# A change to a kernel

A Trainium2 kernel in raw Bass. Each change is traced through the code before it is run; then its result is given, and at the end why.

## The inputs

From the reference program:

~~~python
D_MODEL = 1024
BATCH = 1
SEQ = 1024
DEPTH = 2
GRID_W = 64
CTX_LEN = 256
EPS = 1e-6
NEG = -1e30
Q_BLOCK = 128
ROPE_DIM = 64
ROPE_THETA = 10000.0
A_HEADS = 8
A_KV_HEADS = 2
A_HEAD_DIM = ROPE_DIM
A_WINDOW = 128
B_HEADS = 4
B_HEAD_DIM = ROPE_DIM
C_HEADS = 4
C_Q_RANK = 256
C_KV_RANK = 128
C_NOPE_DIM = 128
C_ROPE_DIM = ROPE_DIM
C_V_DIM = 128
D_HEADS = 8
D_HEAD_DIM = 64
D_WIN_ROWS = 8
D_WIN_COLS = 16
MIX_EVEN = A_HEADS * A_HEAD_DIM + B_HEADS * 2 * B_HEAD_DIM
MIX_ODD = C_HEADS * C_V_DIM + D_HEADS * D_HEAD_DIM
EVEN_SPLITS = (A_HEADS * A_HEAD_DIM, A_KV_HEADS * A_HEAD_DIM, A_KV_HEADS * A_HEAD_DIM, B_HEADS * 2 * B_HEAD_DIM, B_HEADS * 2 * B_HEAD_DIM, B_HEADS * 2 * B_HEAD_DIM, MIX_EVEN)
ODD_SPLITS = (C_Q_RANK, C_KV_RANK, C_ROPE_DIM, D_HEADS * D_HEAD_DIM, D_HEADS * D_HEAD_DIM, D_HEADS * D_HEAD_DIM, MIX_ODD)
IN_EVEN = sum(EVEN_SPLITS)
IN_ODD = sum(ODD_SPLITS)
DEPTH_2 = 1
PLE_DIM = 256
HEAD_DIM = 64
ATTN_WIDTH = D_MODEL // 2
SSM_GROUP = 16
def setup_inputs(seed=0):
    out = dict(first_inputs(seed))
    for name, value in second_inputs(seed + 1).items():
        if name != "x":
            out[name + "_2"] = value
    return out
def setup_inputs(seed=0):
    import zlib
    import numpy as np
    out = dict(_drawn_inputs(seed))
    spreads = {}
    factors = {'ev_norm_g': 8.0,
     'ev_b_ada': 3.395,
     'ev_a_sink': 8.0,
     'ev_b_lambda': 8.0,
     'ev_b_subln_g': 8.0,
     'od_norm_g': 8.0,
     'od_b_ada': 4.978,
     'od_c_q_norm_g': 8.0,
     'od_c_kv_norm_g': 8.0,
     'od_d_rpb': 8.0,
     'final_norm_g': 3.056,
     'mix_norm_2': 8.0,
     'q_norm_2': 8.0,
     'k_norm_2': 8.0,
     'lambda_re_2': 64.0,
     'lambda_im_2': 55.016,
     'log_dt_2': 57.976,
     'b_re_2': 64.0,
     'b_im_2': 64.0,
     'c_re_2': 64.0,
     'c_im_2': 64.0,
     'b_glu_2': 40.836,
     'ple_norm_2': 64.0,
     'p_2': 2.893,
     'w_ple_gate_2': 4.329,
     'w_ple_proj_2': 2.895}
    for name, (base, spread) in spreads.items():
        noise = np.random.default_rng([zlib.crc32(name.encode()), seed]).standard_normal(out[name].shape)
        drawn = base * np.exp(spread * noise) if base else spread * noise
        out[name] = jnp.asarray(drawn.astype(out[name].dtype))
    for name, factor in factors.items():
        out[name] = (out[name] * factor).astype(out[name].dtype)
    return out
~~~

## The kernel

This version passes the check below. Parts that the changes do not touch are left out, as marked.

~~~python
import math
from contextlib import ExitStack
import numpy as np
import concourse.bass as bass
from concourse import mybir
F32 = mybir.dt.float32
ACT = mybir.ActivationFunctionType
ALU = mybir.AluOpType
AX_X = mybir.AxisListType.X
P = 128
D = 1024
KC = D // P
S = 1024
# ... lines 14 to 17 left out
MASKED = -3e30
# ... lines 19 to 26 left out
def shape_constants():
# ... lines 28 to 39 left out
    mult = dilated_multiplicity(delta)
# ... lines 41 to 47 left out
    add = lambda ok: np.where(ok, 0.0, MASKED)
# ... lines 49 to 61 left out
class Ring:
    def __init__(self, tensor, banks, full, drained):
        self.tensor, self.banks, self.full, self.drained = tensor, banks, full, drained
        self.side, self.count, self.total = [], [], {"act": 0, "dve": 0}
# ... lines 66 to 70 left out
    def bank(self, f):
        return self.tensor[:, self.banks[f % len(self.banks)], :]
    def wait_free(self, eng, f):
        if f >= len(self.banks):
            self.wait_drained(eng, f - len(self.banks))
    def wait_full(self, eng, f):
        eng.wait_ge(self.full, f + 1)
    def wait_drained(self, eng, f):
        eng.wait_ge(self.drained[self.side[f]], self.count[f])
    def written(self, ins):
        ins.then_inc(self.full, 1)
    def consumed(self, ins, f):
        ins.then_inc(self.drained[self.side[f]], 1)
def build(nc, io, out):
    x, ctx_in = io["x"][0], io["ctx"][0]
    ctx = ExitStack()
    with ctx:
# ... lines 88 to 107 left out
        RQ = sb("RQ", 16384)
        RW = sb("RW", 2 * 4096)
        RP = sb("RP", 7168)
        RX = sb("RX", 3 * 1024)
        RS = sb("RS", 4 * 512)
        ident = sb("ident", P)
        select = sb("select", 2 * P)
        cond = sb("cond", KC * 32)
# ... lines 116 to 119 left out
        small = sb("small", 344)
        YR = sb("YR", 2 * 512)
# ... lines 122 to 129 left out
        main = Ring(psum, [0, 1, 2, 3, 4], sem("main_full"), {"act": sem("main_read_act"), "dve": sem("main_read_dve")})
        turn = Ring(psum, [5, 6], sem("turn_full"), {"act": sem("turn_read_act"), "dve": sem("turn_read_dve")})
# ... lines 132 to 137 left out
        s_const = sem("const_loaded")
# ... lines 139 to 141 left out
        s_act = sem("act_step")
        s_cond = sem("cond_ready")
# ... lines 144 to 195 left out
        s_lam_in = sem("lambda_sums_ready")
        s_lam = sem("lambda_exponentials_ready")
# ... lines 198 to 215 left out
        sink = cols(8)
        diff_norm = cols(40)
        lam = cols(4)
# ... lines 219 to 272 left out
        def plan_groups(tiles, gain, modulated, by_columns=False):
# ... lines 274 to 276 left out
                g = {"tiles": tiles[at:at + n], "first": xn_count[0] + at, "after": None, "gain": gain, "mod": modulated,
                     "j": 1 if tiles[at] >= NT else 0, "by_columns": by_columns, "fills": [None] * KC, "planned": 0, "side": None}
# ... lines 279 to 281 left out
        def planned(schedule):
            at = {}
            for place, g, n in schedule:
                at.setdefault(place, []).extend((g, k) for k in range(g["planned"], g["planned"] + n))
                g["planned"] += n
            return at
# ... lines 288 to 291 left out
                    xn_group.extend(g["fills"][-1] for _ in g["tiles"])
        def plan_norm(tiles, gain, modulated):
            gs = plan_groups(tiles, gain, modulated)
            jobs = planned([(0, gs[0], KC)])[0]
            number_turns(jobs)
            r = {"kind": "norm", "tiles": [{"t": t, "x": new_x(), "rq": new_rms(), "xn": xn_count[0] + i}
                                           for i, t in enumerate(tiles)], "groups": gs, "jobs": jobs}
# ... lines 299 to 303 left out
        def plan_proj(src, k, ncols, kind, tiles, dst, side="dve", turns=0, lhs=None, gain=None, y=None, turned_by=None,
                      back=False, hooks=None, jobs={}, needs={}):
            n = new_weights(src, k, ncols)
            r = {"kind": kind, "w": n, "dst": dst, "turns": turns, "lhs": lhs or "h", "gain": gain, "y": y, "tiles": [],
                 "back": back}
# ... lines 309 to 322 left out
                r["tiles"].append(j)
# ... lines 324 to 345 left out
        def plan_pairs(kind, pairs, scale, asides=()):
            todo = list(asides)
            for at, u in enumerate(pairs):
# ... lines 349 to 364 left out
                for c in range(n):
                    side = "act" if c % 2 or (n == 3 and c == 2) or kind == "diff" else "dve"
# ... lines 367 to 405 left out
                pairs[-1]["back"] = main.new("dve")
            assert not todo
            return {"kind": kind, "pairs": pairs, "scale": scale, "asides": list(asides)}
# ... lines 409 to 414 stand in the diff
                r["tiles"].append({"t": t, "m": [None, None], "x": new_x(), "xn": xn_count[0] + i, "rq": new_rms(),
                                   "rq2": new_rms() if kind == "final" else None, "at": i, "turned": None})
            r["embedded"] = {}
# ... lines 418 to 422 left out
                r["tiles"][0]["turned"] = [turn.new("dve"), turn.new("act")]
            for i, c in r["order"]:
                if gated_here and c == 0 and i + 1 < len(tiles):
                    r["tiles"][i + 1]["turned"] = [turn.new("dve"), turn.new("act")]
                r["tiles"][i]["m"][c] = weights[ws[c]]["last"] = main.new("dve")
# ... lines 428 to 438 left out
        for j in (0, 2, 1, 3):
            n = new_weights(kview(ada_w[:, j * 512:(j + 1) * 512]), KC, 512, slot=2 + j)
            even_cols["w"].append(n)
# ... lines 442 to 447 stand in the diff
            jobs = planned([(2, gs[1], 4), (3, gs[1], 4), (4, gs[2], 3), (5, gs[2], 3), (6, gs[2], 2)])
            now = {3: [0], 4: [1], 5: [2, 3], 6: [4, 5], 7: [6], 8: [7], 9: [8]}
            r["tiles"] = [{"t": t, "m": main.new("dve"), "hook": None, "jobs": jobs.get(t, []), "now": now.get(t, []),
                           "needs": {4: gs[1], 8: gs[2]}.get(t)} for t in tiles]
            for j in r["tiles"]:
# ... lines 453 to 455 left out
                    r["tiles"][i]["f"] = turn.new("act")
                    r["tiles"][i]["st"] = new_stage(r["tiles"][i]["f"])
                if j["t"] >= 4:
                    number_turns(j["jobs"])
            weights[n]["last"] = r["tiles"][-1]["m"]
# ... lines 461 to 477 left out
            return local + [{"at": at, "k0": S, "w": L, "add": None}], tiles
# ... lines 479 to 502 left out
        stages += [plan_proj(kview(we[:, 2304 + 512 * j:2816 + 512 * j]), KC, 512, "gate", with_ctx, yT[:, 4 * j:4 * j + 4, :],
                             side="act", turns=4, turned_by="both",
                             y=(y_even, 512 * j), gain=(None, "subln")[j]) for j in range(2)]
        first_group = [((4, 1), 0, 2), ((5, 0), 0, 2), ((5, 1), 0, 2), ((6, 0), 0, 2)]
        stages.append(plan_out(io["ev_w_out"][0], with_ctx, yT, None, x_mid, "gated", 1, True,
                               first_group + [((9, 0), 1, 3), ((8, 1), 1, 3), ((9, 1), 1, 2)]))
        out_even = stages[-1]
        wo = io["od_w_in"][0]
        qnT, knT, vm, kpT = q_view(0, 4, 1024), q_view(4096, 4, 1280), q_view(9216, 10, 512), RQ[:, 14336:15616]
        qpT = RX[:, 0:2048].rearrange("p (a b) -> p a b", a=2)
# ... lines 513 to 520 stand in the diff
        wkvb = io["od_c_w_kvb"][0]
        stages.append(plan_direct(kview(wqb), 2, [192 * h for h in range(4)], S, qnT, rhs="cq"))
        stages.append(plan_proj(kview(wqb), 2, 768, "rope_part", tokens, qpT, turns=2, lhs="cq"))
        stages.append(plan_direct(kview(wkvb), 1, [256 * h for h in range(4)], S + L, knT, rhs="ckv"))
        stages.append(plan_proj(kview(wkvb), 1, 1024, "copy", with_ctx, vm, side="act", lhs="ckv"))
# ... lines 526 to 560 left out
        stages += [plan_proj(kview(wo[:, 1984 + 512 * j:2496 + 512 * j]), KC, 512, "gate", tokens, yT2[:, 4 * j:4 * j + 4, :],
                             side="act", turns=4, turned_by="both", y=(y_odd, 512 * j), back=True) for j in range(2)]
        stages.append(plan_out(io["od_w_out"][0], tokens, yT2, x_mid, x_out, "final", 2, False, first_group))
        out_odd = stages[-1]
        gs = out_odd["groups"]
# ... lines 566 to 616 left out
        gs = stages[-1]["groups"]
        out_mix = stages[-1]
        ple = {"kind": "ple", "w": [], "tiles": []}
# ... lines 620 to 623 left out
        for t in tokens:
            fills = [(main.new("act"), main.new("dve")) for _ in range(2)]
            ple["tiles"].append({"t": t, "m": fills, "x": new_x(), "jobs": [turns_ple.get((t, c), []) for c in range(2)],
                                 "needs": {0: gs[0], 4: gs[1]}.get(t)})
            for jobs in ple["tiles"][-1]["jobs"]:
# ... lines 629 to 645 left out
        temp = RS[:, 1536:2048]
# ... lines 647 to 661 left out
        y_stage_of = [j["st"] for s in stages if s["kind"] == "gate" for j in s["tiles"]]
# ... lines 663 to 666 left out
                    for j in s["tiles"]:
# ... lines 668 to 681 left out
        last_norm = all_stages[1]["tiles"][-1]["xn"]
        gates_even_last = [s for s in all_stages if s["kind"] == "gate"][1]["tiles"][-1]["f"]
# ... lines 684 to 694 left out
            t0, n = g["tiles"][0] * P, len(g["tiles"]) * P
# ... lines 696 to 707 left out
        uT = RQ[:, 4096:8192].rearrange("p (g m) -> p g m", g=32)
# ... lines 709 to 711 left out
        xst = [RQ[:, 12288 + 2048 * i:14336 + 2048 * i].rearrange("p (r m) -> p r m", r=16) for i in range(2)]
        locT = RP[:, 0:4096].rearrange("p (g c) -> p g c", g=32)
        ca8 = [RQ[:, 2048 * i:2048 * i + 2048].rearrange("p (r c) -> p r c", r=16) for i in range(2)]
# ... lines 715 to 761 left out
            for i, j in enumerate(ple["tiles"]):
# ... lines 763 to 767 left out
                sp.wait_ge(s_final[r], 32 * len(range(r, len(ple["tiles"]), 3)))
        @block.gpsimd
        def _(gp):
# ... lines 771 to 784 left out
                    turn.wait_full(gp, out_mix["tiles"][i - 3]["turned"][1])
# ... lines 786 to 794 left out
            for st in stages:
                k = st["kind"]
                if k == "norm":
                    for j in st["tiles"]:
# ... lines 799 to 807 left out
                    for i, name in enumerate(("c_re_2", "c_im_2")):
                        c4 = io[name][0].rearrange("(h r t) c n -> h t r c n", h=2, t=2)
                        for half in range(2):
                            for two in range(2):
                                gp.dma_start(c_ordered[i, half, :, :, two, :], c4[half, two]).then_inc(s_order, 16)
# ... lines 813 to 825 left out
                elif k in PAIRS:
# ... lines 827 to 830 left out
                        gp.wait_ge(s_xn, out_odd["tiles"][-1]["xn"] + 1)
# ... lines 832 to 840 left out
                    def build_tables(hp):
# ... lines 842 to 844 left out
                        gp.wait_ge(s_table, table_step(gp.tensor_scalar(rpb_rows, rpb_rows, HD ** 0.5, None, ALU.mult)))
# ... lines 846 to 856 left out
                    def sink_columns(u):
# ... lines 858 to 862 left out
                        gp.tensor_scalar(slots[:, 2 * (u["at"] % 3):2 * (u["at"] % 3) + 2, u["w"]],
                                         sink[:, 2 * u["hp"]:2 * u["hp"] + 2], 1.0, None, ALU.mult).then_inc(s_sink, 1)
# ... lines 865 to 899 left out
                    for j in st["tiles"]:
# ... lines 901 to 907 left out
                elif k in ("gated", "final", "plain"):
# ... lines 909 to 923 left out
                    ts = st["tiles"]
                    gp.wait_ge(s_xn, ts[0]["xn"])
# ... lines 926 to 942 left out
                    for i, j in enumerate(ts):
# ... lines 944 to 948 left out
                        if i + 2 < len(ts):
                            if i >= 1:
                                gp.wait_ge(s_xn, ts[i - 1]["xn"] + 1)
                            load_x(ts[i + 2], src_of(ts[i + 2]))
                elif k == "ssm":
# ... lines 954 to 961 left out
                    for i in range(8):
                        gp.dma_start(locT[16 * i:16 * i + 16, :, 16 * i:P], toeplitz[:, :, 0:P - 16 * i]).then_inc(s_toeplitz, 16)
                    gp.dma_start(b_glu, io["b_glu_2"][0].rearrange("(a n) -> a n", a=1).broadcast_to([P, 512])).then_inc(s_bglu, 16)
                    turn.wait_full(gp, st["ut"][-1])
                    for i in range(2):
                        gp.dma_start(ca8[i], out_weights[i].rearrange("p (r c) -> p r c", r=16)[:, :, 16:144]).then_inc(s_ca_in, 16)
# ... lines 968 to 980 left out
                    load_y_and_gate(out_mix["tiles"][0])
                    gp.dma_start(p_nat, io["p_2"][0, 0].rearrange("(t p) c -> p t c", p=P)).then_inc(s_p, 16)
                    store_gate(st["gates"][12])
                    for j in out_mix["tiles"][1:3]:
# ... lines 985 to 988 left out
                elif k == "ple":
                    ts = st["tiles"]
                    for i, j in enumerate(ts):
                        if i < 3:
                            gp.wait_ge(s_xn, out_mix["tiles"][5 + i]["xn"] + 1)
# ... lines 994 to 997 left out
        def _(pe):
# ... lines 999 to 1004 left out
            def wait_group(g):
                turn.wait_drained(pe, g["fills"][-1])
                turn.wait_drained(pe, g["fills"][-2])
# ... lines 1008 to 1013 left out
                    for i in range(len(g["tiles"])):
# ... lines 1015 to 1017 left out
            pending = []
            later = []
            copied = []
            unturned = None
# ... lines 1022 to 1025 left out
            def turn_stage(st, j):
                pe.wait_ge(s_stage, j["st"] + 1)
                turn.wait_free(pe, j["f"])
                for i in range(st["turns"]):
                    last = pe.transpose(turn.bank(j["f"])[:, i * P:(i + 1) * P],
                                        stage_slot(j["st"])[:, i * P:(i + 1) * P], ident[:, :])
                turn.written(last)
            def ssm_hook(name):
# ... lines 1034 to 1049 left out
                else:
                    pe.wait_ge(s_ca, 1)
                    for q in range(4):
                        fills = prep["tt"][2 * q:2 * q + 2]
                        for f in fills:
                            main.wait_free(pe, f)
                        for r in range(4 * q, 4 * q + 4):
                            cols_r = slice((r % 4) * P, (r % 4 + 1) * P)
                            for j in range(2):
                                for two, f in enumerate(fills):
                                    p64 = slice(64 * two, 64 * two + 64)
# ... lines 1061 to 1096 left out
            def first_modulation(c):
                step = even_cols["steps"][c]
                n, f = step["n"], step["fill"]
                wait_weights(pe, n)
                main.wait_drained(pe, f_cond)
                early.wait_free(pe, f)
                for r in range(2):
                    for g in range(4):
                        kk = 4 * r + g
                        last = pe.matmul(early.bank(f)[32 * g:32 * g + 32, :], cond3[:, kk, :], w_buf(n)[:, kk, :],
                                         start=r == 0, stop=r == 1)
                early.written(last)
                early.wait_drained(pe, f)
                f = step["turned"]
                for b in range(4):
                    last = pe.matmul(early.bank(f)[:, 2 * b:2 * b + 2], mod_part(c)[:, b * P:(b + 1) * P], select3[:, :, 0],
                                     start=True, stop=True)
                early.written(last)
            def first_projection(st):
                n = st["w"]
                g0 = first_norm["groups"][0]
                def products(j, ks):
                    f = j["m"]
                    for kk in ks:
                        if j["t"] == 0:
                            turn.wait_drained(pe, g0["fills"][kk])
# ... lines 1123 to 1127 left out
                pe.wait_ge(s_half, 16)
                for j in st["tiles"][:4]:
                    main.wait_free(pe, j["m"])
# ... lines 1131 to 1139 stand in the diff
                        main.written(products(j, range(4, KC)))
                        turn_groups(j["jobs"])
                    else:
# ... lines 1143 to 1145 left out
                        main.written(products(j, range(KC)))
                    for i in j["now"]:
                        turn_stage(st, st["tiles"][i])
# ... lines 1149 to 1152 left out
            main.written(pe.transpose(main.bank(f_cond)[:, 0:16], cond_rows, ident[0:16, 0:16]))
            pe.wait_ge(s_rows, 16 * N_ROWS)
            main.wait_free(pe, f_vectors)
            main.written(pe.transpose(main.bank(f_vectors)[:, 0:70], vector_rows, ident[0:70, 0:70]))
            pe.wait_ge(s_const, 16 * 3)
            for si, st in enumerate(stages):
# ... lines 1159 to 1164 left out
                elif st is first_proj:
                    first_projection(st)
                    unturned = (st, st["tiles"][-1])
                    later += [(turn, j["f"]) for j in st["tiles"][-2:]] + [(main, st["tiles"][-1]["m"])]
                elif k in ("gated", "final", "plain"):
                    pending += later
                    later.clear()
                    ts = st["tiles"]
# ... lines 1173 to 1178 left out
                                last = pe.transpose(turn.bank(f)[:, b * P:(b + 1) * P], y_tile(j["at"])[:, c0:c0 + P], ident[:, :])
# ... lines 1180 to 1189 left out
                    for i, c in st["order"]:
# ... lines 1191 to 1209 left out
                        main.written(last)
# ... lines 1211 to 1213 left out
                elif k == "direct":
# ... lines 1215 to 1218 left out
                    for e in st["fills"]:
                        main.wait_free(pe, e["m"])
                        kn = weights[n]["k"]
                        for kk in range(kn):
# ... lines 1223 to 1228 stand in the diff
                    n = st["w"]
                    wait_weights(pe, n)
                    for j in st["tiles"]:
# ... lines 1232 to 1245 left out
                        main.written(last)
                        if j["hook"]:
                            ssm_hook(j["hook"])
                        if unturned is not None:
# ... lines 1250 to 1255 stand in the diff
                    if st["turns"]:
# ... lines 1257 to 1265 stand in the diff
                elif k in PAIRS:
                    pending += later
# ... lines 1268 to 1270 left out
                    def scores(u, pieces):
                        for i in range(len(u["qk"])):
                            for pc in pieces:
                                keys = slice(pc["k0"], pc["k0"] + pc["w"])
                                for lane in ((1, 0) if k == "diff" else (0, 1)):
# ... lines 1276 to 1280 left out
                                    if i == len(u["qk"]) - 1:
                                        main.written(last)
# ... lines 1283 to 1288 left out
                        for i, (lane, at, _) in enumerate(ch["tiles"]):
# ... lines 1290 to 1292 left out
                    def pair_values(u, chunks):
# ... lines 1294 to 1296 left out
                        for ch in u["turns"][chunks]:
                            turn.wait_drained(pe, ch["f"])
                            for i, (lane, at, kt) in enumerate(ch["tiles"]):
                                p_t = pair_turned(ch["c"])[:, i * P:(i + 1) * P]
                                vc = u["vc"][lane]
                                first, final = at == 0, at == n_last * P
# ... lines 1303 to 1361 left out
                elif k == "ssm":
# ... lines 1363 to 1373 left out
                    for q, f in enumerate(st["ut"]):
# ... lines 1375 to 1378 left out
                        turn.written(last)
# ... lines 1380 to 1383 left out
                    for q, fills in enumerate(st["send"]):
                        for j, f in enumerate(fills):
                            main.wait_free(pe, f)
                            for r in range(4 * q, 4 * q + 4):
                                for two in range(2):
                                    last = pe.matmul(main.bank(f)[64 * two:64 * two + 64, (r % 4) * P:(r % 4 + 1) * P],
                                                     endT[:, r, j, 64 * two:64 * two + 64], uT[:, 2 * r + two, :],
                                                     start=True, stop=True)
                            main.written(last)
                        gate_job()
                    for _ in range(4):
                        gate_job()
# ... lines 1396 to 1411 stand in the diff
                        turn.wait_free(pe, f)
                        for b in range(4):
                            last = pe.transpose(turn.bank(f)[:, b * P:(b + 1) * P], y_loc[:, s, b * P:(b + 1) * P], ident[:, :])
                        turn.written(last)
                    gate_job()
                    pe.wait_ge(s_wglu, 16)
                    for s, f in enumerate(st["glu"]):
# ... lines 1419 to 1422 left out
                        main.written(last)
# ... lines 1424 to 1428 left out
                    for j in st["tiles"]:
# ... lines 1430 to 1453 left out
        def vector_ssm_prep(dve, st, step, sig, drained, mark):
            tt, ts, stt = dve.tensor_tensor, dve.tensor_scalar, dve.scalar_tensor_tensor
# ... lines 1456 to 1556 left out
        def vector_ssm(dve, st, step, sig, drained, fence, mark):
            tt, ts, stt = dve.tensor_tensor, dve.tensor_scalar, dve.scalar_tensor_tensor
# ... lines 1559 to 1564 left out
            for q, (fr, fi) in enumerate(st["send"]):
                rs = slice(4 * q, 4 * q + 4)
# ... lines 1567 to 1576 left out
                drained(main, tt(vst[0][:, rs, :], vst[0][:, rs, :], ta, A), fr)
                drained(main, tt(vst[1][:, rs, :], vst[1][:, rs, :], tb, B), fi)
# ... lines 1579 to 1605 left out
            sig(last, s_yglu)
        @block.vector
        def _(dve):
            made, latest = {}, [None]
            def sig(ins, s, first=0):
                made[s.name] = made.get(s.name, first) + 1
                ins.then_inc(s, 1)
                latest[0] = (s, made[s.name])
            def fence():
                if latest[0]:
                    dve.wait_ge(*latest[0])
            def step(ins):
                sig(ins, s_dve)
                fence()
            def mark(s):
                fence()
                sig(dve.memset(dummy[:, 0:1], 0.0), s)
            def drained(ring, ins, f):
                sig(ins, ring.drained["dve"])
            tt, ts, stt = dve.tensor_tensor, dve.tensor_scalar, dve.scalar_tensor_tensor
            sig(dve.memset(cond[:, :], 0.0), s_cond)
            dve.memset(epsc, EPS)
            dve.memset(zero, 0.0)
            step(dve.memset(sclc[:, :, :], 0.0))
            step(dve.memset(temp, 0.0))
            main.wait_full(dve, f_vectors)
# ... lines 1632 to 1643 stand in the diff
                fence()
                c = cos_t[:, t * 64:(t + 1) * 64].unsqueeze(1).broadcast_to([P, heads, 64])
                p3 = ps.rearrange("p (h c) -> p h c", h=heads)
                step_out = tt(st_out.rearrange("p (h c) -> p h c", h=heads), p3, c, ALU.mult)
                p4 = ps.rearrange("p (h a e) -> p h a e", h=heads, a=2)
                t4 = temp[:, 0:64 * heads].rearrange("p (h a e) -> p h a e", h=heads, a=2)
                s4 = sin_t[:, t * 64:(t + 1) * 64].rearrange("p (a e) -> p a e", a=2).unsqueeze(1)
                tt(t4[:, :, :, 0:16], p4[:, :, :, 16:32], s4[:, :, :, 0:16].broadcast_to([P, heads, 2, 16]), ALU.mult)
                last = tt(t4[:, :, :, 16:32], p4[:, :, :, 0:16], s4[:, :, :, 16:32].broadcast_to([P, heads, 2, 16]), ALU.mult)
                if f is None:
                    step(last)
                else:
                    drained(main, last, f)
                    fence()
                return tt(st_out, st_out, temp[:, 0:64 * heads], ALU.add)
# ... lines 1659 to 1663 left out
                    n = len(g["tiles"]) * P
# ... lines 1665 to 1692 left out
            def modulation(a, c):
# ... lines 1694 to 1700 left out
                if a["part"] == "cols":
                    (f,) = step["turned"]
                    if layer == 1 and c == 1:
                        for g in all_stages[1]["groups"]:
                            turn.wait_drained(dve, g["fills"][-1])
# ... lines 1706 to 1733 left out
            def first_modulation(c):
                step = even_cols["steps"][c]
                f, j = step["fill"], step["j"]
                early.wait_full(dve, f)
                drained(early, dve.tensor_copy(mod_part(c), early.bank(f)), f)
                f = step["turned"]
                early.wait_full(dve, f)
                drained(early, tt(modc[:, 4 * j:4 * j + 4, :], early.bank(f)[:, 0:8].rearrange("p (b j) -> p b j", j=2),
                                  bada[0][:, 4 * j:4 * j + 4].unsqueeze(2).broadcast_to([P, 4, 2]), ALU.add), f)
            def first_scales(half):
                fence()
                ks = slice(4 * half, 4 * half + 4)
                for j in range(2):
                    last = stt(sclc[:, j, ks], modc[:, 8 + 4 * half:12 + 4 * half, j], 1.0, ngain[0][:, ks], ALU.add, ALU.mult)
                sig(last, s_scale)
                fence()
            y_g = [0]
            unturned = None
            for si, st in enumerate(stages):
                k = st["kind"]
                if k == "norm":
                    for j in st["tiles"][:4]:
                        norm_tile(j)
                    first_modulation(0)
# ... lines 1758 to 1763 stand in the diff
                    mark(s_mod)
                    mods[0] += 1
                    dve.wait_ge(s_mod, mods[0])
                    normed_groups(st["jobs"][4:])
                    for j in st["tiles"][4:8]:
                        norm_tile(j)
                    dve.wait_ge(s_tabs, 16 * 3)
                elif k in ("gated", "final", "plain"):
                    if k == "final":
                        dve.wait_ge(s_mask, 32)
                    def product(j):
                        i = j["at"]
                        dve.wait_ge(s_yg[i % 3], 48 * (i // 3 + 1))
                        sig(tt(y_tile(i), y_tile(i), gate_tile(i), ALU.mult), s_prod)
# ... lines 1778 to 1780 left out
                        drained(turn, dve.tensor_copy(product_turned(j["at"])[:, 0:4, :].rearrange("p k t -> p (k t)"), turn.bank(f)), f)
                    ts_ = st["tiles"]
# ... lines 1783 to 1786 left out
                    for i, c in st["order"]:
# ... lines 1788 to 1798 left out
                        if k == "plain":
                            drained(main, tt(xt[:, sl], main.bank(f), xt[:, sl], ALU.add), f)
                        else:
                            g0 = D if j["t"] >= NT else 0
                            drained(main, tt(temp, main.bank(f), gate[:, g0 + 512 * c:g0 + 512 * c + 512], ALU.mult), f)
# ... lines 1804 to 1826 left out
                    for j in st["tiles"]:
# ... lines 1828 to 1839 left out
                            norm_tile(first_norm["tiles"][8])
# ... lines 1841 to 1843 left out
                            norm_tile(first_norm["tiles"][9])
                elif k in PROJ:
                    if k == "latent_in":
                        dve.wait_ge(s_rope, 32)
                    for j in st["tiles"]:
                        f, t = j["m"], j["t"]
                        if k in ("copy", "ssm_in"):
                            unturned = None
# ... lines 1852 to 1867 left out
                        else:
# ... lines 1869 to 1889 left out
                            elif k == "latent_in":
                                rs = j["rq"] % 8
# ... lines 1892 to 1905 left out
                            elif k == "qknorm":
                                rs = j["rq"] % 8
# ... lines 1908 to 1918 left out
                        unturned = (st, j) if st["turns"] else None
                        normed_groups(j["jobs"])
                    if unturned is not None and stages[si + 1]["kind"] not in PROJ:
                        if turn.side[unturned[1]["f"]] == "dve":
                            turned(*unturned)
                        unturned = None
                elif k in PAIRS:
# ... lines 1926 to 1931 left out
                    if k == "diff":
                        dve.wait_ge(s_lam, 1)
                        step(tt(lam[:, 2:3], lam[:, 1:2], lam[:, 0:1], ALU.subtract))
                        step(ts(lam[:, 3:4], lam[:, 2:3], -LAM_INIT, None, ALU.add))
                    def minima(u, lane, c):
# ... lines 1937 to 1947 left out
                        add = pc["add"][lane] if k == "grid" and pc["add"] is not None else pc["add"]
                        if add is None:
                            add = zero.broadcast_to([P, pc["w"]])
# ... lines 1951 to 1968 left out
                            n = len(ch["tiles"]) * P
# ... lines 1970 to 1986 left out
                    def pair_y(u):
# ... lines 1988 to 2008 left out
                        drained(main, tt(o, main.bank(u["back"])[:, 0:P].rearrange("p (l c) -> p l c", l=2), r, ALU.mult), u["back"])
# ... lines 2010 to 2058 left out
                elif k == "ssm_prep":
                    vector_ssm_prep(dve, st, step, sig, drained, mark)
                elif k == "ssm":
                    vector_ssm(dve, st, step, sig, drained, fence, mark)
                elif k == "ple":
                    for i, j in enumerate(st["tiles"]):
                        xt = x_slot(j["x"])
                        wait_x(dve, j["x"])
                        for c, (fg, fp) in enumerate(j["m"]):
# ... lines 2068 to 2071 left out
                            drained(main, tt(so, main.bank(fp), so, ALU.mult), fp)
# ... lines 2073 to 2076 left out
        def _(act):
            steps = [0]
            def step(ins):
                steps[0] += 1
                ins.then_inc(s_act, 1)
                act.wait_ge(s_act, steps[0])
            fn = act.activation
            def inverse_rms(rq, n, scale=1.0):
                step(fn(rstd[:, rq % 8, 0:n], ssq[:, rq % 8, 0:n], ACT.Ln, bias=epsc, scale=scale))
                fn(rstd[:, rq % 8, 0:n], rstd[:, rq % 8, 0:n], ACT.Exp, scale=-0.5).then_inc(s_rstd, 1)
# ... lines 2087 to 2095 left out
                    n = len(g["tiles"]) * P
# ... lines 2097 to 2143 left out
                for j in st.get("tiles", []) if st["kind"] in ("latent_in", "qknorm") else []:
# ... lines 2145 to 2164 left out
            load(select[:, :], io["k_select"], s_const)
            load(sink, row(io["ev_a_sink"][0], 8), s_const)
            load(YR[:, 0:256], io["ev_b_lambda"][0].rearrange("(a r) c -> a (r c)", a=1).broadcast_to([P, 256]), s_const)
            act.wait_ge(s_cond, 1)
# ... lines 2169 to 2176 stand in the diff
            other_set = False
            unturned = None
            for si, st in enumerate(stages):
                k = st["kind"]
                if other_set and k not in ("gate", "ssm", "ssm_prep", "ple", "ada", "copy", "ssm_in"):
# ... lines 2182 to 2184 left out
                if k == "norm":
                    for j in st["tiles"][:4]:
                        norm_tile(j)
# ... lines 2188 to 2193 stand in the diff
                    for j in st["tiles"]:
                        if j["t"] < 4:
                            normed_groups(j["jobs"])
                        if j["t"] == 2:
                            norm_tile(first_norm["tiles"][9])
                        for i in j["now"]:
                            turned(st, st["tiles"][i])
                        if j["t"] >= 4:
                            normed_groups(j["jobs"])
                    unturned = (st, st["tiles"][-1])
                elif k in ("gated", "final", "plain"):
                    if k == "gated":
                        act.wait_ge(s_mod, 3)
                    def product_out(j):
                        f = j["turned"][1]
                        turn.wait_full(act, f)
                        turn.consumed(fn(product_turned(j["at"])[:, 4:8, :].rearrange("p k t -> p (k t)"), turn.bank(f), ACT.Copy), f)
                    if st["gated_here"]:
                        product_out(st["tiles"][0])
                    for i, c in st["order"]:
                        j = st["tiles"][i]
                        if st["gated_here"] and c == 0 and i + 1 < len(st["tiles"]):
                            product_out(st["tiles"][i + 1])
# ... lines 2217 to 2240 left out
                elif k in PROJ:
# ... lines 2242 to 2247 left out
                    for j in st["tiles"]:
# ... lines 2249 to 2278 left out
                        unturned = (st, j) if st["turns"] else None
                        normed_groups(j["jobs"])
                    if unturned is not None and stages[si + 1]["kind"] not in PROJ:
                        if turn.side[unturned[1]["f"]] == "act":
                            turned(*unturned)
                        unturned = None
                elif k in PAIRS:
# ... lines 2286 to 2304 left out
                            n = len(ch["tiles"]) * P
                            turn.consumed(fn(pair_turned(ch["c"])[:, 0:n], turn.bank(ch["f"])[:, 0:n], ACT.Copy), ch["f"])
                    def pair_outputs(u):
# ... lines 2308 to 2318 left out
                        fn(pair_out(u["g"]), bank_o[:, 0:P], ACT.Copy).then_inc(s_ot, 1)
                    if k == "diff":
# ... lines 2321 to 2333 left out
                        fn(diff_norm, diff_norm, ACT.Exp, scale=-0.5).then_inc(s_rstd, 1)
# ... lines 2335 to 2352 left out
                elif k == "ssm_prep":
                    act.wait_ge(s_param, 16 * N_PARAM)
                    fn(sp16[3], ldt, ACT.Exp).then_inc(s_a, 1)
# ... lines 2356 to 2359 left out
                    fn(sp16[13], sp16[9], ACT.Sin).then_inc(s_a, 1)
                elif k == "ssm":
# ... lines 2362 to 2374 left out
                    for q, f in enumerate(st["y"]):
                        main.wait_full(act, f)
                        gs = slice(8 * (q // 2) + q % 2, 8 * (q // 2) + 8, 2)
# ... lines 2378 to 2384 left out
                    for s, f in enumerate(st["glu"]):
                        main.wait_drained(act, f)
                        fn(glu_slot(s), glu_slot(s), ACT.Sigmoid).then_inc(s_a, 1)
# ... lines 2388 to 2390 left out
                    for j in st["tiles"]:
# ... lines 2392 to 2411 left out
~~~

## The check

Each version is built for the chip and then run in the instruction-level simulator with its race detector on. The run must end, and the outputs must be finite and agree with the reference within bounds. A version can fail by a data race, a semaphore race, a deadlock, NaN or inf, wrong values, a read of memory that it has not written, or a refusal by the build. The simulator fills memory that was never written with NaN and refuses most reads of bytes that still belong to an earlier tile.

## Change 1, to the kernel above

~~~diff
--- before.py
+++ after.py
@@ -409,6 +409,8 @@
         def plan_out(w_out, tiles, yT, src, dst, kind, gain, modulated, schedule, gated_here=False):
             ws = [new_weights(kview(w_out[:, 512 * j:512 * j + 512]), KC, 512) for j in range(2)]
             gs = plan_groups(tiles, gain, modulated, kind == "gated")
+            for g in gs[1:] if kind == "gated" else ():
+                g["side"] = "act"
             r = {"kind": kind, "w": ws, "yT": yT, "src": src, "dst": dst, "tiles": [], "groups": gs, "gated_here": gated_here,
                  "jobs": planned([(place, gs[g], n) for place, g, n in schedule])}
             for i, t in enumerate(tiles):
@@ -442,6 +444,7 @@
             even_cols["steps"].append({"n": n, "j": j, "fill": early.new("dve"), "turned": early.new("dve")})
         stages += [even_cols, plan_norm(with_ctx, 0, True)]
         first_norm, gs = stages[-1], stages[-1]["groups"]
+        gs[1]["side"] = "act"
         def plan_first(src, tiles, dst):
             n = new_weights(src, KC, 512)
             r = {"kind": "rope", "w": n, "dst": dst, "turns": 4, "lhs": "h", "gain": None, "back": False}
@@ -513,8 +516,7 @@
         cqT = RP[:, 0:2048].rearrange("p (a b) -> p a b", a=2)
         ckvT = RP[:, 2048:3328].rearrange("p (a b) -> p a b", a=1)
         gs = out_even["groups"]
-        gs[2]["side"] = "act"
-        turns_odd = planned([(i, gs[2], 1) for i in range(8)])
+        turns_odd = planned([(i, gs[2], 2 if i == 4 else 1) for i in range(7)])
         stages.append(plan_proj(kview(wo[:, 0:448]), KC, 448, "latent_in", with_ctx, (cqT, ckvT, kpT), turns=4,
                                 jobs=turns_odd, needs={0: gs[1], 8: gs[2]}))
         wqb = io["od_c_w_qb"][0]
@@ -1131,9 +1133,8 @@
                     products(j, range(4))
                     if j["t"] == 0:
                         turn_groups([(g0, 4), (g0, 5)])
-                    if j["t"] == 1:
-                        first_modulation(2)
-                first_modulation(3)
+                    if j["t"] in (1, 2):
+                        first_modulation(j["t"] + 1)
                 wait_weights(pe, n)
                 for j in st["tiles"]:
                     if j["t"] < 4:
@@ -1223,6 +1224,10 @@
                             last = pe.matmul(main.bank(e["m"])[:, 0:e["n"]], w_buf(n)[:, kk, e["c0"]:e["c0"] + P],
                                              src[:, kk, e["t0"]:e["t0"] + e["n"]], start=kk == 0, stop=kk == kn - 1)
                         main.written(last)
+                        if unturned is not None and e is st["fills"][1]:
+                            turn_stage(*unturned)
+                            pending.append((turn, unturned[1]["f"]))
+                            unturned = None
                     later += [(main, e["m"]) for e in st["fills"][-2:]]
                 elif k in PROJ:
                     settle()
@@ -1250,6 +1255,9 @@
                             turn_stage(*unturned)
                         unturned = (st, j) if st["turns"] else None
                         turn_groups(j["jobs"])
+                    if k == "latent_in":
+                        pending.append((turn, st["tiles"][-2]["f"]))
+                        continue
                     if unturned is not None and stages[si + 1]["kind"] not in PROJ:
                         turn_stage(*unturned)
                         unturned = None
@@ -1257,9 +1265,7 @@
                         fs = [(turn, j["f"]) for j in st["tiles"][-2:]] + [(main, st["tiles"][-1]["m"])]
                     else:
                         fs = [(main, st["tiles"][-1]["m"])]
-                    if k == "latent_in":
-                        pending += fs
-                    elif k == "copy":
+                    if k == "copy":
                         copied += fs
                     else:
                         later += fs
@@ -1396,16 +1402,22 @@
                     pe.wait_ge(s_ssm, 1)
                     pe.wait_ge(s_ca_in, 32)
                     pe.wait_ge(s_toeplitz, 16 * 8)
-                    for i, f in enumerate(st["y"]):
-                        q, two = i // 2, i % 2
-                        p64 = slice(64 * two, 64 * two + 64)
-                        main.wait_free(pe, f)
-                        for r in range(4 * q, 4 * q + 4):
-                            o = main.bank(f)[:, (r % 4) * P:(r % 4 + 1) * P]
-                            pe.matmul(o, uT[:, 2 * r + two, :], locT[:, 2 * r + two, :], start=True, stop=False)
+                    for q in range(4):
+                        fills = st["y"][2 * q:2 * q + 2]
+                        rs = range(4 * q, 4 * q + 4)
+                        at = lambda f, r: main.bank(f)[:, (r % 4) * P:(r % 4 + 1) * P]
+                        for two, f in enumerate(fills):
+                            main.wait_free(pe, f)
+                            for r in rs:
+                                pe.matmul(at(f, r), uT[:, 2 * r + two, :], locT[:, 2 * r + two, :], start=r == rs[0], stop=False)
+                        for r in rs:
                             for j in range(2):
-                                last = pe.matmul(o, xst[j][p64, r, :], ca8[j][p64, r, :], start=False, stop=j == 1)
-                        main.written(last)
+                                for two, f in enumerate(fills):
+                                    p64 = slice(64 * two, 64 * two + 64)
+                                    final = r == rs[-1] and j == 1
+                                    last = pe.matmul(at(f, r), xst[j][p64, r, :], ca8[j][p64, r, :], start=False, stop=final)
+                                    if final:
+                                        main.written(last)
                     gate_job()
                     main.wait_drained(pe, st["y"][-1])
                     for s, f in enumerate(st["gt"]):
@@ -1632,12 +1644,13 @@
             drained(main, dve.tensor_copy(vectors, main.bank(f_vectors)[:, 0:70]), f_vectors)
             main.wait_drained(dve, f_vectors)
             step(ts(subg, subg, 1.0 - LAM_INIT, None, ALU.mult))
-            dve.wait_ge(s_const, 16 * 3)
-            lv = YR[:, 0:256].rearrange("p (i c) -> p i c", i=4)
-            step(tt(temp[:, 0:128].rearrange("p (a c) -> p a c", a=2), lv[:, 0:4:2, :], lv[:, 1:4:2, :], ALU.mult))
-            step(dve.tensor_reduce(lam[:, 0:2], temp[:, 0:128].rearrange("p (a c) -> p a c", a=2), AX_X, ALU.add))
-            step(ts(sink, sink, -1.0, None, ALU.mult))
-            mark(s_lam_in)
+            def lambda_sums():
+                dve.wait_ge(s_const, 16 * 3)
+                lv = YR[:, 0:256].rearrange("p (i c) -> p i c", i=4)
+                step(tt(temp[:, 0:128].rearrange("p (a c) -> p a c", a=2), lv[:, 0:4:2, :], lv[:, 1:4:2, :], ALU.mult))
+                step(dve.tensor_reduce(lam[:, 0:2], temp[:, 0:128].rearrange("p (a c) -> p a c", a=2), AX_X, ALU.add))
+                step(ts(sink, sink, -1.0, None, ALU.mult))
+                mark(s_lam_in)
             mods = [0]
             ple_n = 0
             def rope(ps, heads, st_out, t, f=None):
@@ -1758,6 +1771,7 @@
                     first_modulation(1)
                     first_scales(0)
                     normed_groups(st["jobs"][:4])
+                    lambda_sums()
                     first_modulation(2)
                     first_modulation(3)
                     first_scales(1)
@@ -2169,8 +2183,6 @@
             main.wait_full(act, f_cond)
             main.consumed(fn(cond3[:, :, 0:2], main.bank(f_cond)[:, 0:16].rearrange("p (j k) -> p k j", j=2), ACT.Silu), f_cond)
             act.preload_act_table_set("natural_log_exp_and_others")
-            act.wait_ge(s_lam_in, 1)
-            fn(lam[:, 0:2], lam[:, 0:2], ACT.Exp).then_inc(s_lam, 1)
             ada_cols = res = 0
             finals = 0
             ple_n = 0
@@ -2188,6 +2200,8 @@
                     for half in range(2):
                         act.wait_ge(s_scale, half + 1)
                         normed_groups(st["jobs"][4 * half:4 * half + 4])
+                    act.wait_ge(s_lam_in, 1)
+                    fn(lam[:, 0:2], lam[:, 0:2], ACT.Exp).then_inc(s_lam, 1)
                     for j in st["tiles"][4:9]:
                         norm_tile(j)
                 elif st is first_proj:
~~~

### Trace

1. The hunks in the diff's order.
   - `plan_out`: gated groups after the first get `side = "act"`; this sets the drainers of turn banks 5 and 6.
   - `first_norm`: `gs[1]["side"] = "act"`.
   - `turns_odd`: group 2's eight turns move to tiles 0..6, two of them at tile 4. The late `gs[2]["side"]` line goes.
   - PE `first_projection`: `first_modulation(2)` and `(3)` run after tiles 1 and 2.
   - PE `direct`: a carried `unturned` is turned after `fills[1]`.
   - PE `PROJ`: `latent_in` leaves its last tile unturned, appends one pending turn and continues.
   - PE `ssm`: the y products run per pair of main banks, with new start flags.
   - DVE: the lambda sums become a function, called between `normed_groups(st["jobs"][:4])` and `first_modulation(2)`.
   - ACT: the lambda Exp moves behind the two `s_scale` halves.

2. Gated sides. `plan_groups` makes `"side": None`, and the new loop sets "act" on `gs[1]` and `gs[2]` before `planned(...)`. `gs[2]` was already "act" and modulated with the same `by_columns`, so ACT has a path for such a group. Could PE miss a drain? `wait_group` waits `fills[-1]` and `fills[-2]`. With one drainer, the last count covers all eight. ACT's modulation data is guarded by `act.wait_ge(s_mod, 3)`. The lines where ACT runs the gated jobs are left out. On the printed lines this closes.

3. First norm group 1. Tiles 2 and 3 carry four jobs each: 4 + 4 = 8 = KC. ACT runs `if j["t"] < 4: normed_groups(j["jobs"])`. Its scales: ACT has passed `act.wait_ge(s_scale, half + 1)` for half 1, so `s_scale` is 2, after `first_scales(1)` and all four `first_modulation` calls on DVE. Can layer 1 overwrite `modc` early? DVE's `modulation` waits `turn.wait_drained(dve, g["fills"][-1])` for every group, and for this group that is now ACT's last read. Is there a cycle with `norm_tile(first_norm["tiles"][9])`, which ACT runs after the tile 2 jobs? Those jobs need PE's transposes of tiles 4..7, normed in the previous stage, so PE does not need tile 9 for them. No cycle.

4. Turn counts. The old plan gave 8 × 1. The new one gives tiles 0..3 one each, tile 4 two, tiles 5 and 6 one each: 4 + 2 + 2 = 8. `needs={8: gs[2]}` still comes after the last job at tile 6. The two fills at tile 4 use the two-bank ring, each waiting for the fill two before it. ACT takes them in the same order, so this closes.

5. `first_projection`. New order: tile 0 products, turns (g0,4) and (g0,5), tile 1 products, modulation 2, tile 2 products, modulation 3, tile 3 products. The modulation order 2, 3 still matches DVE's, so the early fills keep their order. Could PE block in `early.wait_drained(pe, f)`? DVE needs g0 turns 0..3, issued before, then `lambda_sums`, which needs only the `s_const` loads. Turns 4 and 5 need fills 2 and 3 drained, and that needs `s_scale` 1 only. ACT waits for `s_scale` 2 with turns 4 and 5 outstanding, but PE needs no further turn before modulation 3. Tiles 0..3 hold main banks that were open together already, and modulation 3 now runs with one fewer open.

6. Lambda. DVE writes `temp[:, 0:128]`, reads `YR[:, 0:256]` and writes `lam` and `sink`. Every operation goes through `step`, which signals and fences, and `wait_ge(s_const, 48)` moved with the block. The Trainium skill's VectorE page says that a same-engine read after write needs a semaphore; the fences supply it. Does ACT deadlock on `s_lam_in`? It now waits after both `s_scale` halves. DVE sends `s_scale` 1, then `s_lam_in`, then `s_scale` 2, none of which needs ACT's Exp. The consumer `dve.wait_ge(s_lam, 1)` stands in the diff stage. Does another tile overwrite YR before the later read? The printed YR users are the output stages, which lie behind this DVE code. The GpSimd wait before its `sink` read is left out.

7. `latent_in` to `direct`. The last tile, 9, is a context tile. The first direct stage uses `rhs="cq"` over S = 1024, that is tiles 0..7 of `cqT` (2 × 1024 columns), so it does not need tile 9. PE turns tile 6 in iteration 7, tile 7 in iteration 8 and tile 8 in iteration 9. It then waits for tile 8 through pending, runs direct fills 0 and 1, and turns tile 9.
   Does `fills[1]` (tokens 512..1023) read tile 7's columns before they are drained? The pending entry names only tile 8's turn. If both turns have one drainer, tile 8's count includes tile 7's. This stage gives no `turned_by="both"`, unlike the gate stages. The line that gives the side is left out, as is the direct stage's `settle`. The one-side reading fits the call.

8. Deadlock around tile 9. Both vector engines still end `latent_in` with `turned(*unturned)` because `direct` is not PROJ, so one of them waits for tile 9's turn before any direct drain. PE must issue fills 0 and 1 first. With five main banks, these wait for fills five earlier, which are `latent_in` tiles 5 and 6, drained before. PE then passes `s_stage` and `turn.wait_free` (tile 7's drain), and the wait ends. Tile 9's `ckvT` and `kpT`: the direct stage appends that turn to pending, and `rope_part` begins with `settle()`, ahead of the `ckv` stages. The dropped main wait protected only a bank, and `wait_free` still guards bank reuse.

9. SSM y. For q = 0, fills y[0] and y[1] and r = 0..3. In each bank r = 0 has `start=True`; r = 1..3 have False. The Trainium skill's PSUM page states that the first matmul clears the bits of the whole 2 KiB bank, and that a later matmul without it overwrites where the bit is clear. So the columns of r = 1..3 are overwritten, then each gets two additions (j = 0, 1). No second start clears a partial sum. For q = 3, r = 12..15 runs the same way with y[6] and y[7].
   The interleaved halves use rows 0..63 and 64..127. The PSUM page warns that different row tiles may not write one bank at once; here half 0 writes only `fills[0]` and half 1 only `fills[1]`. `written` comes on r = 4q + 3, j = 1, first for two = 0 and then for two = 1, so the full count rises in fill order. The TensorE page states that matmuls complete in program order. Ring needs: two banks at a time out of five, drained by ACT in that order. Operands, slices and shapes are the old ones, and `at` is called only within its own q.

10. Weighing. No certain fault appears. The riskiest new access is the direct stage's read of tile 7's `cqT` behind tile 8's pending turn; it rests on one drainer side, with tile 9 covered by `pending.append((turn, unturned[1]["f"]))` and `settle()`. The SSM accumulation closes with `start=r == rs[0]`. The forecast is that the version passes, with a data race at the `latent_in` hand-off as the leading alternative.

Verdict before the run: it passes the check (chance of passing: 80 in 100).

### Result

The version failed with a data race.

~~~text
RaceCondition: Single-core race (core 0)
READ(small) without proper synchronization with prior op WRITE(small) which is DVE instruction #2, but this READ is only synchronized with DVE instructions through #1.
Prior Instruction I-11554 : DVE Memset out=[dt.float32@small_set+298:[[344, 128], [1, 1]]] mode=Const constant=897988541 
Current Instruction I-17248 : ACT Activation wait:S[act_step]>=1 out=[dt.float32@small_set+182:[[344, 128], [1, 1]]] in=[dt.float32@small_set+118:[[344, 128], [1, 1]], dt.float32@small_set+298:[[344, 128], [1, 1]], 0.0009765625, 0] func=ActivationFunctionType.Ln  update:S[act_step]++1
~~~

## Trying a fix

ACT's `Ln` reads column 298 of `small` while it is ordered only behind DVE instruction #1. The writer, a one-column memset of 897988541 (the fp32 bits of 1e-6), is `dve.memset(epsc, EPS)`, DVE #2. Instruction #1 is the `cond` memset, the only one of the first three that signals, on `s_cond`. The reader is `inverse_rms` with `bias=epsc`; its own wait, `act_step` at 1, orders ACT alone. Before the change, `act.wait_ge(s_lam_in, 1)` stood ahead of the stage loop and covered `epsc` too. The change moved it behind the first `norm_tile` calls. The repair must order `epsc` before those calls. Moving the wait back would undo the change, so `s_cond`, which ACT already awaits, is raised after both `epsc` and `zero`; the latter had the same exposure.

~~~diff
--- before.py
+++ after.py
@@ -1636,7 +1636,7 @@
                 sig(ins, ring.drained["dve"])
             tt, ts, stt = dve.tensor_tensor, dve.tensor_scalar, dve.scalar_tensor_tensor
-            sig(dve.memset(cond[:, :], 0.0), s_cond)
             dve.memset(epsc, EPS)
             dve.memset(zero, 0.0)
+            sig(dve.memset(cond[:, :], 0.0), s_cond)
             step(dve.memset(sclc[:, :, :], 0.0))
             step(dve.memset(temp, 0.0))
~~~

The `cond` memset becomes DVE #3, so ACT's existing wait for `s_cond` at 1 also covers #1 and #2, `epsc` and `zero`. No semaphore count, memory size or instruction total changes, and these memsets wait for nothing, so no deadlock arises. The remaining risk is a second fault hidden by the early stop: another early ACT access that leaned on `s_lam_in` in a left-out line, or the `latent_in` hand-off. Passing is more likely than not. Chance of passing: 80 in 100.

The patched version passed the check.

The run confirms that raising `s_cond` after the `epsc` memset cures the fault; the patched version was not run on a chip. The whole change stays, and only ACT's first `s_cond` wait now also covers two more memsets. The try says that `zero` "had the same exposure": its only printed read is DVE's own `zero.broadcast_to`, so no exposure on ACT is shown. Moving the increment to the `zero` memset would also order `epsc`.

## Why change 1 failed

A wait on another engine's semaphore, raised by a compute instruction, covers that engine's compute up to the instruction that carries the increment, and nothing after it. The checker's own wording, "only synchronized with DVE instructions through #1", applies that rule. Before the change ACT's wait on `mark(s_lam_in)`, far later in DVE's program, stood ahead of ACT's stage loop and so ordered that loop's reads of `epsc` too.

On the chip nothing ordered the read either. The memset is issued at DVE's very start, so a stale read there looks unlikely. Not run.

The trace in hindsight. Step 6 went wrong. It took the removed `act.wait_ge(s_lam_in, 1)` as a lambda wait only, asked about deadlock and the use of `lam` and `YR`, and never listed what else that wait ordered for ACT.

The printed code gives the warning: `inverse_rms` reads `bias=epsc`, and `dve.memset(epsc, EPS)` has no `sig`. With the lambda wait moved, the ACT norm branch calls `norm_tile` for four tiles before its wait on `s_scale`. The body of ACT's `norm_tile` is left out, and the message confirms the early Ln.

Step 6 also says that the printed YR users are the output stages; the printed lines name `YR` only at its allocation, at ACT's lambda load and in `lv`, so that point was not shown. Step 8 says that both engines end with `turned(*unturned)`; the `turn.side` test lets only the named side do it. Step 10's alternative race at the `latent_in` hand-off is not what the message reports. The patched version keeps those lines, and the simulator accepted them.

To carry over. When a change moves a cross-engine wait later, list every earlier access on the producing engine that the wait also covered, such as constants set by memsets without an increment, and check that something else still orders each conflicting access now ahead of the wait.
